# A change to a kernel

A Trainium2 kernel in raw Bass for eight cores. Each change is traced through the code before it is run; then its result is given, and at the end why.

## The inputs

From the reference program:

~~~python
D_MODEL = 1024
BATCH = 8
SEQ = 2048
DEPTH = 1
DEC_BATCH = 128
DEC_SEQ = 4
PAST_LEN = 16384
D_MIX = D_MODEL
D_CONV = D_MIX // 2
D_POOL = D_MIX - D_CONV
POOL_WINDOWS = (2, 4, 8, 16)
N_POOL_GROUPS = len(POOL_WINDOWS)
POOL_GC = D_POOL // N_POOL_GROUPS
POOL_MAX = max(POOL_WINDOWS)
CONV_W = 3
D_IN = 4 * D_CONV + 2 * D_POOL
EPS = 1e-6
def setup_inputs(seed: int = 0) -> dict:
    key = jax.random.key(seed)
    ks = jax.random.split(key, 12)
    f32 = jnp.float32
    x_prompt = jax.random.normal(ks[0], (BATCH, SEQ, D_MODEL), f32)
    x_sample = jax.random.normal(ks[1], (DEC_BATCH, DEC_SEQ, D_MODEL), f32)
    state_conv = jax.random.normal(ks[2], (DEPTH, DEC_BATCH, CONV_W - 1, D_CONV), f32)
    state_pool = jax.random.normal(ks[3], (DEPTH, DEC_BATCH, POOL_MAX - 1, D_POOL), f32)
    norm_g = 1.0 + 0.02 * jax.random.normal(ks[4], (DEPTH, D_MODEL), f32)
    w_in = jax.random.normal(ks[5], (DEPTH, D_MODEL, D_IN), f32) * D_MODEL ** -0.5
    conv_w = jax.random.normal(ks[6], (DEPTH, CONV_W, D_CONV), f32) * CONV_W ** -0.5
    pool_w = jax.random.normal(ks[7], (DEPTH, N_POOL_GROUPS, POOL_GC, POOL_GC), f32) * POOL_GC ** -0.5
    pool_scale = 1.0 + 0.02 * jax.random.normal(ks[8], (DEPTH, D_POOL), f32)
    w_out = jax.random.normal(ks[9], (DEPTH, D_MIX, D_MODEL), f32) * D_MIX ** -0.5
    final_g = 1.0 + 0.02 * jax.random.normal(ks[10], (D_MODEL,), f32)
    return {"x_prompt": x_prompt, "x_sample": x_sample,
            "state_conv": state_conv, "state_pool": state_pool,
            "norm_g": norm_g, "w_in": w_in, "conv_w": conv_w, "pool_w": pool_w,
            "pool_scale": pool_scale, "w_out": w_out, "final_g": final_g}
~~~

## The kernel

This version passes the check below.

~~~python
import contextlib
import numpy as np
import concourse.bass as bass
import concourse.mybir as mybir
from concourse.bass_utils import run_bass_kernel_spmd
F32 = mybir.dt.float32
BF16 = mybir.dt.bfloat16
AF = mybir.ActivationFunctionType
ALU = mybir.AluOpType
N_CORES = 8
D = 1024
NKC = 8
SEQ = 2048
NS = 16
TPOS = 4
EPS = 1e-6
COL_B, COL_C, COL_U, COL_ZA, COL_V, COL_ZB = 0, 512, 1024, 1536, 2048, 2560
COLS = {"b": COL_B, "c": COL_C, "u": COL_U, "za": COL_ZA, "v": COL_V, "zb": COL_ZB}
WINDOWS = (2, 4, 8, 16)
GS_DOWN = (3, 2, 1, 0)
S = 4
NXS = 8
W_PIECES = [[(COL_V + 128 * g, 128)] for g in GS_DOWN] + [[(COL_ZB + 256, 256)], [(COL_ZB, 256)]] + [
    [(COL_U + 128 * j, 128), (COL_C + 128 * j, 128), (COL_ZA + 128 * j, 128), (COL_B + 128 * j, 128)]
    for j in range(4)]
def _w_in_layout():
    off = 0
    table = {}
    rng = []
    for k, subs in enumerate(W_PIECES):
        p0 = off
        for (c0, n) in subs:
            for c in range(c0, c0 + n, 128):
                table[c] = (k, off + (c - c0), n)
            off += NKC * n
        rng.append((p0, off))
    return table, rng, off
W_TABLE, W_RNG, W_TOT = _w_in_layout()
class Count:
    def __init__(self, sem, keys):
        self.sem = sem
        self.keys = list(keys)
        self.number = {k: i + 1 for i, k in enumerate(self.keys)}
        self.raised = 0
    def n(self, key):
        return self.number[key]
    def up(self, key):
        assert self.keys[self.raised] == key, (self.keys[self.raised], key)
        self.raised += 1
        return self.sem
class Steps:
    def __init__(self, sem):
        self.sem = sem
        self.n = 0
    def up(self):
        self.n += 1
        return self.sem
class Engine:
    def __init__(self, e):
        self.e = e
        self.seen = {}
    def wait_ge(self, sem, value):
        if self.seen.get(sem.name, 0) < value:
            self.seen[sem.name] = value
            self.e.wait_ge(sem, value)
def build_program():
    nc = bass.Bass("TRN2", target_bir_lowering=False)
    def din(name, shape):
        return nc.dram_tensor(name, list(shape), F32, kind="ExternalInput")
    def dout(name, shape):
        return nc.dram_tensor(name, list(shape), F32, kind="ExternalOutput")
    xp = din("xp", [SEQ, D]).ap()
    xs_d = din("xs", [NS * TPOS, D]).ap()
    sp_d = din("sp", [128, 4, 15 * NS]).ap()
    ng_d = din("ng", [1, D]).ap()
    fg_d = din("fg", [128, D]).ap()
    win_d = din("w_in", [128, W_TOT]).ap()
    const_d = din("consts", [128, 16 + 8 * NS]).ap()
    pw_d = din("pw", [4, 128, 128]).ap().rearrange("g c d -> c g d")
    wout_d = din("w_out", [128, NKC * D]).ap()
    yp = dout("yp", [SEQ, D]).ap()
    ys_d = dout("ys", [NS * TPOS, D]).ap()
    ncp_d = dout("ncp", [128, 4, 2]).ap()
    npp_d = dout("npp", [128, 4, 15]).ap()
    ncs_d = dout("ncs", [128, 4, 2 * NS]).ap()
    nps_d = dout("nps", [128, 4, 15 * NS]).ap()
    with contextlib.ExitStack() as es:
        def sb(name, shape, dt=F32):
            return es.enter_context(nc.sbuf_tensor(name, list(shape), dt))
        def ps(name, shape, dt=F32):
            return es.enter_context(nc.psum_tensor(name, list(shape), dt))
        def sem(name):
            return es.enter_context(nc.semaphore(name))
        w_in = sb("w_in_bf", [128, W_TOT], BF16)
        w_out = sb("w_out_bf", [128, 2, NKC, 512], BF16)
        pw = sb("pw_bf", [128, 4, 128], BF16)
        gb = sb("gb", [128, D])
        fgb = sb("fgb", [128, D])
        consts = sb("consts_sb", [128, 16 + 8 * NS])
        cw = consts[:, 0:12]
        psc = consts[:, 12:16]
        sc = consts[:, 16:16 + 8 * NS].rearrange("p (j n) -> p j n", j=4)
        ident_bf = sb("ident_bf", [128, 128], BF16)
        invcnt = sb("invcnt", [128, 16])
        neghalf = sb("neghalf", [128, 1])
        ones = sb("ones_row", [1, 128])
        tmpfix = sb("tmpfix", [128, 16])
        xt = [sb(f"xt{i}", [128, D]) for i in range(NXS)]
        xt_s = sb("xt_s", [128, D])
        xsb = [sb(f"xsb{i}", [128, D], BF16) for i in range(2)]
        hT = [sb(f"hT{i}", [128, NKC, 512], BF16) for i in range(2)]
        hT_s = sb("hT_s", [128, NKC, 64], BF16)
        NSUB = 17
        ssx = sb("ssx", [128, NSUB])
        rx = sb("rx", [128, NSUB])
        ssh = sb("ssh", [128, NSUB])
        rh = sb("rh", [128, NSUB])
        sa = [sb(f"sa{i}", [128, 512]) for i in range(2)]
        Ab = [sb(f"A{i}", [128, 512]) for i in range(2)]
        sa_s = sb("sa_s", [128, 64])
        Ab_s = sb("Ab_s", [128, 64])
        cu_ext = sb("cu_ext", [128, 4, 514])
        cu_ext_s = sb("cu_ext_s", [128, 4, 96])
        v_ext = sb("v_ext", [128, 4, 527])
        v_ext_s = sb("v_ext_s", [128, 4, 304])
        sbz = [sb(f"sbz{g}", [128, 512]) for g in range(4)]
        sbz_s = sb("sbz_s", [128, 4, 64])
        wsb = {w: sb(f"s{w}buf", [128, 527]) for w in WINDOWS}
        pooled = [sb(f"pooled{g}", [128, 512], BF16) for g in range(4)]
        pooledS = [sb(f"pooledS{g}", [128, 64], BF16) for g in range(4)]
        mix = sb("mix", [128, NKC, 512], BF16)
        mix_s = sb("mix_s", [128, NKC, 64], BF16)
        junk = sb("junk", [128, D], BF16)
        pT = ps("pT", [128, 1024], BF16)
        pP = [ps(f"pP{i}", [128, 512]) for i in range(4)]
        pW = ps("pW", [128, 512])
        pO = [ps("pO0", [128, 512]), ps("pO1", [128, 512])]
        gain_row = hT[1][0:1, 0:4, :].rearrange("p k t -> p (k t)").bitcast(F32)
        pT3 = pT[:].rearrange("p (k t) -> p k t", k=NKC)
        first_banks = [[pT[:, 0:512], pO[0].bitcast(BF16)[:, 0:512]],
                       [pW.bitcast(BF16)[:, 0:512], pO[1].bitcast(BF16)[:, 0:512]]]
        def first_bank(gs, h):
            return first_banks[gs % 2][h].rearrange("p (k t) -> p k t", k=4)
        def rows(gs):
            return 64 if gs == 16 else 128
        def xtile(gs):
            return xt_s if gs == 16 else xt[gs % NXS]
        def ntok(b):
            return 64 if b == S else 512
        def unit(b):
            return 16 if b == S else 1
        def hT_of(b):
            return hT_s if b == S else hT[b % 2]
        def mix_of(b):
            return mix_s if b == S else mix
        def pooled_of(b, g):
            return pooledS[g] if b == S else pooled[g]
        def cu(b, j, lo, hi):
            return cu_ext_s[:, j, lo:hi] if b == S else cu_ext[:, j, lo:hi]
        def vx(b, g, lo, hi):
            return v_ext_s[:, g, lo:hi] if b == S else v_ext[:, g, lo:hi]
        def v_new(b, g):
            return vx(b, g, 15 * unit(b), 15 * unit(b) + ntok(b))
        def cu_new(b, j):
            return cu(b, j, 2 * unit(b), 2 * unit(b) + ntok(b))
        def sbz_of(b, g):
            return sbz_s[:, g, :] if b == S else sbz[g][:, :]
        def sa_of(b, j):
            return sa_s[:, :] if b == S else sa[j % 2][:, :]
        def A_of(b, j):
            return Ab_s[:, :] if b == S else Ab[j % 2][:, :]
        GROUP = {0: (0, S), 1: (1,), 2: (2,), 3: (3,)}
        CHUNKS = []
        for b in range(4):
            CHUNKS += [(x, "v", g) for x in GROUP[b] for g in GS_DOWN]
            CHUNKS += [(x, "zb", g) for g in GS_DOWN for x in GROUP[b]]
            for j in range(4):
                CHUNKS += [(x, kind, j) for kind in ("u", "c", "za", "b") for x in GROUP[b]]
        PLACE = {c: i for i, c in enumerate(CHUNKS)}
        SUBS = [0, 1, 2, 3, 16] + list(range(4, 16))
        OUTS = [0, 1, 2, 3, 16] + list(range(4, 16))
        UNITS = {0: [(gs, h) for h in range(2) for gs in OUTS[:5]]}
        for b in range(1, 4):
            UNITS[b] = [(gs, h) for gs in range(4 * b, 4 * b + 4) for h in range(2)]
        ALL_UNITS = UNITS[0] + UNITS[1] + UNITS[2] + UNITS[3]
        HALVES = [(gs, h) for gs in range(4) for h in range(2)] + [16] + list(range(4, 16))
        BG = [(x, g) for b in range(4) for x in GROUP[b] for g in GS_DOWN]
        BJ = [(x, j) for b in range(4) for j in range(4) for x in GROUP[b]]
        PB = [(b, g) for b in range(4) for g in GS_DOWN]
        PJ = [(b, j) for b in range(4) for j in range(4)]
        SQ = ["warm"] + [("x", gs) for gs in SUBS[:5]] + [("x", gs) for gs in range(4, 8)]
        SQ += [("h", gs) for gs in OUTS[:5]]
        SQ += [("x", gs) for gs in range(8, 12)] + [("h", gs) for gs in range(4, 8)]
        SQ += [("x", gs) for gs in range(12, 16)] + [("h", gs) for gs in range(8, 16)]
        pe_g = Count(sem("pe_g"), range(2))
        pe_tr = Count(sem("pe_tr"), HALVES)
        pe_ch = Count(sem("pe_ch"), CHUNKS)
        pe_pw = Count(sem("pe_pw"), PB[:4] + [(S, "all")] + PB[4:])
        pe_out = Count(sem("pe_out"), ALL_UNITS)
        a_sq = Count(sem("a_sq"), SQ)
        a_ev = Count(sem("a_ev"), SUBS)
        a_ch = Count(sem("a_ch"), [c for c in CHUNKS if c[1] in ("v", "zb", "u", "za")])
        a_t1 = Count(sem("a_t1"), BJ)
        d_init = Count(sem("d_init"), ["zeros", "halo"])
        d_sc = Count(sem("d_sc"), ["in"])
        d_g = Count(sem("d_g"), [0, 1])
        d_xs = Count(sem("d_xs"), HALVES)
        d_ev = Count(sem("d_ev"), range(4))
        d_ch = Count(sem("d_ch"), [c for c in CHUNKS if c[1] in ("c", "b")])
        d_pl = Count(sem("d_pl"), BG)
        d_vr = Count(sem("d_vr"), PB[:12])
        d_cr = Count(sem("d_cr"), PJ[:12])
        d_yb = Count(sem("d_yb"), BG)
        d_ya = Count(sem("d_ya"), BJ)
        d_th = Count(sem("d_th"), ALL_UNITS)
        d_ty = Count(sem("d_ty"), OUTS)
        d_own = Steps(sem("d_own"))
        p_id = Count(sem("p_id"), ["neghalf", "ones", "bf"])
        p_rx = Count(sem("p_rx"), SUBS)
        p_sum = Count(sem("p_sum"), BG)
        p_rh = Count(sem("p_rh"), OUTS)
        p_own = Steps(sem("p_own"))
        m_x = [sem(f"m_x{i}") for i in range(NXS)]
        m_xs = sem("m_xs")
        m_g = sem("m_g")
        m_fg = sem("m_fg")
        m_const = sem("m_const")
        m_sp = sem("m_sp")
        m_stout = sem("m_stout")
        m_pw = sem("m_pw")
        m_w = [sem(f"m_w{k}") for k in range(len(W_PIECES))]
        m_wo = [sem(f"m_wo{h}") for h in range(2)]
        m_y = [sem(f"m_y{i}") for i in range(NXS)]
        m_ys = sem("m_ys")
        def evac(chunk):
            return a_ch if chunk[1] in ("v", "zb", "u", "za") else d_ch
        def x_landed(gs):
            return (m_xs, 16) if gs == 16 else (m_x[gs % NXS], 16 * (gs // NXS + 1))
        def out_bank(gs, h):
            return pO[h] if OUTS.index(gs) % 2 == 0 else pP[2 + h]
        def last_in_bank(b, h):
            return [gs for gs in OUTS if OUTS.index(gs) % 2 == 1 and (gs // 4 == b or (b == 0 and gs == 16))][-1]
        out_banks = [pO[0], pO[1], pP[2], pP[3]]
        def block_of(gs):
            return 0 if gs == 16 else gs // 4
        def out_place(gs, h):
            return UNITS[block_of(gs)].index((gs, h)) % 4
        def out_bank(gs, h):
            return out_banks[out_place(gs, h)]
        def bank_before(gs, h):
            n = ALL_UNITS.index((gs, h))
            before = [u for u in ALL_UNITS[:n] if out_place(*u) == out_place(gs, h)]
            return before[-1] if before else None
        def last_in_bank(b, k):
            return [u for u in UNITS[b] if out_place(*u) == 2 + k][-1]
        block = es.enter_context(nc.Block())
        @block.tensor
        def _(t):
            pe = Engine(t)
            def spread_gain(i):
                pe.wait_ge(m_g, 16)
                pe.wait_ge(p_id.sem, p_id.n("ones"))
                t.matmul(pP[i][:, :], lhsT=ones[:, :], rhs=gain_row[:, i * 512:(i + 1) * 512], start=True,
                         stop=True).then_inc(pe_g.up(i), 1)
            def keep_busy(n):
                pe.wait_ge(d_init.sem, d_init.n("zeros"))
                for _ in range(n):
                    t.matmul(pP[3][:, :], lhsT=pooled[1][:, 0:128], rhs=pooled[0][:, :], start=True, stop=True)
            def first_transposes(gs):
                pe.wait_ge(p_id.sem, p_id.n("bf"))
                if gs >= 2:
                    pe.wait_ge(a_ev.sem, a_ev.n(gs - 2))
                    pe.wait_ge(d_ev.sem, d_ev.n(gs - 2))
                for h in range(2):
                    pe.wait_ge(d_xs.sem, d_xs.n((gs, h)))
                    for kc in range(4 * h, 4 * h + 4):
                        ins = t.transpose(out=first_bank(gs, h)[:, kc - 4 * h, :], in_=xsb[gs % 2][:, kc * 128:(kc + 1) * 128],
                                          identity=ident_bf[:, :])
                    ins.then_inc(pe_tr.up((gs, h)), 1)
            def transposes(gs, q):
                m = rows(gs)
                pe.wait_ge(d_xs.sem, d_xs.n(gs))
                if gs == 16:
                    pe.wait_ge(d_ev.sem, d_ev.n(2))
                pe.wait_ge(a_ev.sem, a_ev.n(gs) - 1)
                for kc in range(NKC):
                    ins = t.transpose(out=pT3[:, kc, 0:m], in_=xsb[q][0:m, kc * 128:(kc + 1) * 128],
                                      identity=ident_bf[0:m, 0:m])
                ins.then_inc(pe_tr.up(gs), 1)
            def project(b, kind, i):
                c = (b, kind, i)
                place = PLACE[c]
                n = ntok(b)
                bank = pP[place % 4]
                if place >= 4:
                    was = CHUNKS[place - 4]
                    pe.wait_ge(evac(was).sem, evac(was).n(was))
                elif place < 2:
                    pe.wait_ge(d_g.sem, d_g.n(place))
                if kind == "v" and i < 2 and b in (1, 2, 3):
                    pe.wait_ge(d_th.sem, d_th.n(last_in_bank(b - 1, 1 - i)))
                piece, off, width = W_TABLE[COLS[kind] + 128 * i]
                pe.wait_ge(m_w[piece], 16)
                if kind == "v":
                    for gs in ([16] if b == S else range(4 * b, 4 * b + 4)):
                        pe.wait_ge(a_ev.sem, a_ev.n(gs))
                        if gs < 4:
                            pe.wait_ge(d_ev.sem, d_ev.n(gs))
                for kc in range(NKC):
                    ins = t.matmul(bank[:, 0:n], lhsT=w_in[:, off + kc * width:off + kc * width + 128],
                                   rhs=hT_of(b)[:, kc, 0:n], start=(kc == 0), stop=(kc == NKC - 1))
                ins.then_inc(pe_ch.up(c), 1)
            def pool_map(b, g):
                pe.wait_ge(d_pl.sem, d_pl.n((b, g)))
                pe.wait_ge(m_pw, 16)
                if (b, g) != (0, 3):
                    before = (S, 0) if (b, g) == (1, 3) else PB[PB.index((b, g)) - 1]
                    pe.wait_ge(d_yb.sem, d_yb.n(before))
                t.matmul(pW[:, :], lhsT=pw[:, g, :], rhs=pooled[g][:, :], start=True,
                         stop=True).then_inc(pe_pw.up((b, g)), 1)
            def pool_map_sample():
                pe.wait_ge(d_pl.sem, d_pl.n((S, 0)))
                pe.wait_ge(d_yb.sem, d_yb.n((0, 0)))
                for g in GS_DOWN:
                    ins = t.matmul(pW[:, g * 64:(g + 1) * 64], lhsT=pw[:, g, :], rhs=pooledS[g][:, :], start=True,
                                   stop=True)
                ins.then_inc(pe_pw.up((S, "all")), 1)
            def out_matmul(b, gs, h, i):
                m = rows(gs)
                c0 = 0 if gs == 16 else (gs % 4) * 128
                kc = (7, 6, 5, 4, 0, 1, 2, 3)[i]
                if kc >= 4:
                    pe.wait_ge(d_yb.sem, d_yb.n((b, kc - 4)))
                else:
                    pe.wait_ge(d_ya.sem, d_ya.n((b, kc)))
                if i == 0:
                    pe.wait_ge(m_wo[h], 16)
                    before = bank_before(gs, h)
                    if before:
                        pe.wait_ge(d_th.sem, d_th.n(before))
                    else:
                        pe.wait_ge(d_ev.sem, d_ev.n(3))
                    if out_place(gs, h) >= 2:
                        for x in GROUP[block_of(gs)]:
                            pe.wait_ge(a_ch.sem, a_ch.n((x, "za", 3)))
                            pe.wait_ge(d_ch.sem, d_ch.n((x, "b", 3)))
                ins = t.matmul(out_bank(gs, h)[0:m, :], lhsT=mix_of(b)[:, kc, c0:c0 + m], rhs=w_out[:, h, kc, :],
                               start=(i == 0), stop=(i == 7))
                if i == 7:
                    ins.then_inc(pe_out.up((gs, h)), 1)
            def project_out(gs, h):
                for i in range(8):
                    out_matmul(S if gs == 16 else gs // 4, gs, h, i)
            def project_out_first(b):
                for gs, h in UNITS[b][:2]:
                    for i in range(7):
                        out_matmul(b, gs, h, i)
                for gs, h in UNITS[b][:2]:
                    out_matmul(b, gs, h, 7)
            keep_busy(5)
            spread_gain(0)
            spread_gain(1)
            keep_busy(4)
            first_transposes(0)
            keep_busy(3)
            first_transposes(1)
            keep_busy(4)
            first_transposes(2)
            keep_busy(4)
            first_transposes(3)
            for g in GS_DOWN:
                project(0, "v", g)
                if g == 1:
                    transposes(16, 0)
            for g in GS_DOWN:
                project(S, "v", g)
            for g in GS_DOWN:
                project(0, "zb", g)
                project(S, "zb", g)
            for j in range(4):
                project(0, "u", j)
                project(S, "u", j)
                pool_map(0, 3 - j)
                for kind in ("c", "za", "b"):
                    project(0, kind, j)
                    project(S, kind, j)
            project_out_first(0)
            pool_map_sample()
            transposes(4, 1)
            project_out(2, 0)
            transposes(5, 0)
            project_out(3, 0)
            project_out(16, 0)
            project_out(0, 1)
            project_out(1, 1)
            transposes(6, 1)
            project_out(2, 1)
            transposes(7, 0)
            project_out(3, 1)
            project_out(16, 1)
            for b in range(1, 4):
                for g in GS_DOWN:
                    project(b, "v", g)
                for g in GS_DOWN:
                    project(b, "zb", g)
                for j in range(4):
                    project(b, "u", j)
                    pool_map(b, 3 - j)
                    for kind in ("c", "za", "b"):
                        project(b, kind, j)
                    if b < 3:
                        transposes(4 * b + 4 + j, (j + 1) % 2)
                project_out_first(b)
                for gs, h in UNITS[b][2:]:
                    project_out(gs, h)
        @block.scalar
        def _(t):
            act = Engine(t)
            def square(kind, gs):
                m = rows(gs)
                if kind == "x":
                    act.wait_ge(*x_landed(gs))
                else:
                    act.wait_ge(d_th.sem, d_th.n((gs, 1)))
                act.wait_ge(a_sq.sem, a_sq.n((kind, gs)) - 1)
                src = xtile(gs)
                dst = ssx if kind == "x" else ssh
                t.activation(out=junk[0:m, :], in_=src[0:m, :], func=AF.Square,
                             accum_out=dst[0:m, gs:gs + 1]).then_inc(a_sq.up((kind, gs)), 1)
            def first_evacuate(gs):
                act.wait_ge(pe_tr.sem, pe_tr.n((gs, 0)))
                t.activation(out=hT[0][:, 0:4, gs * 128:(gs + 1) * 128], in_=first_bank(gs, 0),
                             func=AF.Copy).then_inc(a_ev.up(gs), 1)
            def evacuate(gs):
                m = rows(gs)
                act.wait_ge(pe_tr.sem, pe_tr.n(gs))
                c0 = 0 if gs == 16 else (gs % 4) * 128
                dst = hT_of(S if gs == 16 else gs // 4)
                t.activation(out=dst[:, :, c0:c0 + m], in_=pT3[:, :, 0:m],
                             func=AF.Copy).then_inc(a_ev.up(gs), 1)
            def bank_of(c):
                return pP[PLACE[c] % 4][:, 0:ntok(c[0])]
            def take_v(b, g):
                c = (b, "v", g)
                act.wait_ge(pe_ch.sem, pe_ch.n(c))
                if b == 0:
                    act.wait_ge(d_init.sem, d_init.n("halo"))
                elif b != S:
                    act.wait_ge(d_vr.sem, d_vr.n((b - 1, g)))
                t.activation(out=v_new(b, g), in_=bank_of(c), func=AF.Copy).then_inc(a_ch.up(c), 1)
            def take_zb(b, g):
                c = (b, "zb", g)
                act.wait_ge(pe_ch.sem, pe_ch.n(c))
                if b not in (0, S):
                    act.wait_ge(d_yb.sem, d_yb.n((b - 1, g)))
                t.activation(out=sbz_of(b, g), in_=bank_of(c), func=AF.Silu).then_inc(a_ch.up(c), 1)
            def take_u(b, j):
                c = (b, "u", j)
                act.wait_ge(pe_ch.sem, pe_ch.n(c))
                if b == 0:
                    act.wait_ge(d_init.sem, d_init.n("halo"))
                elif b != S:
                    act.wait_ge(d_cr.sem, d_cr.n((b - 1, j)))
                t.activation(out=cu_new(b, j), in_=bank_of(c), func=AF.Copy).then_inc(a_ch.up(c), 1)
            def sa_A_free(b, j):
                if b == S:
                    return (S, j - 1) if j > 0 else None
                if j >= 2:
                    return (b, j - 2)
                return (b - 1, j + 2) if b > 0 else None
            def take_za(b, j):
                c = (b, "za", j)
                act.wait_ge(pe_ch.sem, pe_ch.n(c))
                if sa_A_free(b, j):
                    act.wait_ge(d_ya.sem, d_ya.n(sa_A_free(b, j)))
                t.activation(out=sa_of(b, j), in_=bank_of(c), func=AF.Silu).then_inc(a_ch.up(c), 1)
            def first_tap(b, j):
                act.wait_ge(d_ch.sem, d_ch.n((b, "c", j)))
                act.wait_ge(m_const, 16)
                if b == S:
                    act.wait_ge(d_sc.sem, d_sc.n("in"))
                if sa_A_free(b, j):
                    act.wait_ge(d_ya.sem, d_ya.n(sa_A_free(b, j)))
                t.activation(out=A_of(b, j), in_=cu(b, j, 0, ntok(b)), func=AF.Copy,
                             scale=cw[:, 3 * j:3 * j + 1]).then_inc(a_t1.up((b, j)), 1)
            act.wait_ge(p_id.sem, p_id.n("neghalf"))
            t.activation(out=junk[:, 0:1], in_=neghalf[:, 0:1], func=AF.Silu).then_inc(a_sq.up("warm"), 1)
            square("x", 0)
            square("x", 1)
            square("x", 2)
            first_evacuate(0)
            square("x", 3)
            first_evacuate(1)
            first_evacuate(2)
            first_evacuate(3)
            square("x", 16)
            for g in GS_DOWN:
                take_v(0, g)
                if g == 1:
                    evacuate(16)
            for g in GS_DOWN:
                take_v(S, g)
            for g in GS_DOWN:
                take_zb(0, g)
                take_zb(S, g)
            for j in range(4):
                take_u(0, j)
                take_u(S, j)
                first_tap(0, j)
                first_tap(S, j)
                take_za(0, j)
                take_za(S, j)
                if j == 2:
                    square("x", 4)
                    square("x", 5)
                elif j == 3:
                    square("x", 6)
            evacuate(4)
            square("x", 7)
            evacuate(5)
            square("h", 0)
            square("h", 1)
            evacuate(6)
            square("h", 2)
            evacuate(7)
            square("h", 3)
            square("h", 16)
            for b in range(1, 4):
                for g in GS_DOWN:
                    take_v(b, g)
                for g in GS_DOWN:
                    take_zb(b, g)
                    if b < 3 and g in (3, 1):
                        square("x", 4 * b + 4 + (0 if g == 3 else 1))
                for j in range(4):
                    take_u(b, j)
                    first_tap(b, j)
                    take_za(b, j)
                    if b < 3 and j < 2:
                        square("x", 4 * b + 6 + j)
                    if b < 3:
                        evacuate(4 * b + 4 + j)
                for s in range(4):
                    square("h", 4 * b + s)
        @block.vector
        def _(t):
            dve = Engine(t)
            def normalise(gs, q):
                m = rows(gs)
                dve.wait_ge(p_rx.sem, p_rx.n(gs))
                dve.wait_ge(pe_tr.sem, pe_tr.n((2, 1) if gs == 16 else (3, 1) if gs == 4 else 16 if gs == 5 else gs - 2))
                t.scalar_tensor_tensor(out=xsb[q][0:m, :], in0=xtile(gs)[0:m, :], scalar=rx[0:m, gs:gs + 1],
                                       in1=gb[0:m, :], op0=ALU.mult, op1=ALU.mult).then_inc(d_xs.up(gs), 1)
            def first_normalise(gs):
                dve.wait_ge(p_rx.sem, p_rx.n(gs))
                dve.wait_ge(d_g.sem, d_g.n(1))
                if gs >= 2:
                    dve.wait_ge(pe_tr.sem, pe_tr.n((gs - 2, 1)))
                for h in range(2):
                    cs = slice(h * 512, (h + 1) * 512)
                    t.scalar_tensor_tensor(out=xsb[gs % 2][:, cs], in0=xt[gs][:, cs], scalar=rx[:, gs:gs + 1],
                                           in1=gb[:, cs], op0=ALU.mult,
                                           op1=ALU.mult).then_inc(d_xs.up((gs, h)), 1)
            def first_evacuate(gs):
                dve.wait_ge(pe_tr.sem, pe_tr.n((gs, 1)))
                t.tensor_copy(out=hT[0][:, 4:8, gs * 128:(gs + 1) * 128],
                              in_=first_bank(gs, 1)).then_inc(d_ev.up(gs), 1)
            def pool_diff(b, g):
                w = WINDOWS[g]
                u = unit(b)
                dve.wait_ge(p_sum.sem, p_sum.n((b, g)))
                first = t.scalar_tensor_tensor(
                    out=pooled_of(b, g)[:, :], in0=wsb[w][:, 15 * u:15 * u + ntok(b)], scalar=1.0 / w,
                    in1=v_new(b, g), op0=ALU.mult, op1=ALU.subtract)
                if b != 0:
                    first.then_inc(d_pl.up((b, g)), 1)
                else:
                    first.then_inc(d_own.up(), 1)
                    dve.wait_ge(d_own.sem, d_own.n)
                    n = w - 1
                    t.tensor_tensor(out=tmpfix[:, 0:n], in0=wsb[w][:, 15:15 + n], in1=invcnt[:, 0:n],
                                    op=ALU.mult).then_inc(d_own.up(), 1)
                    dve.wait_ge(d_own.sem, d_own.n)
                    t.tensor_tensor(out=pooled[g][:, 0:n], in0=tmpfix[:, 0:n], in1=v_ext[:, g, 15:15 + n],
                                    op=ALU.subtract).then_inc(d_pl.up((b, g)), 1)
                if b < 3:
                    dve.wait_ge(d_pl.sem, d_pl.n((b, g)))
                    t.tensor_copy(out=v_ext[:, g, 0:15], in_=v_ext[:, g, 512:527]).then_inc(d_vr.up((b, g)), 1)
            def pool_out(b, g, bank, key):
                dve.wait_ge(pe_pw.sem, pe_pw.n(key))
                dve.wait_ge(a_ch.sem, a_ch.n((b, "zb", g)))
                dve.wait_ge(m_const, 16)
                t.scalar_tensor_tensor(out=mix_of(b)[:, 4 + g, :], in0=bank, scalar=psc[:, g:g + 1],
                                       in1=sbz_of(b, g), op0=ALU.mult, op1=ALU.mult).then_inc(d_yb.up((b, g)), 1)
            def bank_of(c):
                return pP[PLACE[c] % 4][:, 0:ntok(c[0])]
            def times_c(b, j):
                c = (b, "c", j)
                dve.wait_ge(pe_ch.sem, pe_ch.n(c))
                dve.wait_ge(a_ch.sem, a_ch.n((b, "u", j)))
                t.tensor_tensor(out=cu_new(b, j), in0=bank_of(c), in1=cu_new(b, j),
                                op=ALU.mult).then_inc(d_ch.up(c), 1)
            def conv(b, j):
                c = (b, "b", j)
                u = unit(b)
                n = ntok(b)
                A = A_of(b, j)
                dve.wait_ge(a_t1.sem, a_t1.n((b, j)))
                if b == S:
                    dve.wait_ge(d_sc.sem, d_sc.n("in"))
                t.scalar_tensor_tensor(out=A, in0=cu(b, j, u, u + n), scalar=cw[:, 3 * j + 1:3 * j + 2], in1=A,
                                       op0=ALU.mult, op1=ALU.add).then_inc(d_own.up(), 1)
                dve.wait_ge(d_own.sem, d_own.n)
                t.scalar_tensor_tensor(out=A, in0=cu(b, j, 2 * u, 2 * u + n), scalar=cw[:, 3 * j + 2:3 * j + 3],
                                       in1=A, op0=ALU.mult, op1=ALU.add).then_inc(d_own.up(), 1)
                dve.wait_ge(pe_ch.sem, pe_ch.n(c))
                dve.wait_ge(a_ch.sem, a_ch.n((b, "za", j)))
                t.tensor_tensor(out=sa_of(b, j), in0=bank_of(c), in1=sa_of(b, j),
                                op=ALU.mult).then_inc(d_ch.up(c), 1)
                dve.wait_ge(d_own.sem, d_own.n)
                dve.wait_ge(d_ch.sem, d_ch.n(c))
                t.tensor_tensor(out=mix_of(b)[:, j, :], in0=A, in1=sa_of(b, j),
                                op=ALU.mult).then_inc(d_ya.up((b, j)), 1)
                if b < 3:
                    t.tensor_copy(out=cu_ext[:, j, 0:2], in_=cu_ext[:, j, 512:514]).then_inc(d_cr.up((b, j)), 1)
            def residual(gs, h):
                m = rows(gs)
                x = xtile(gs)[0:m, h * 512:(h + 1) * 512]
                dve.wait_ge(pe_out.sem, pe_out.n((gs, h)))
                t.tensor_tensor(out=x, in0=out_bank(gs, h)[0:m, :], in1=x, op=ALU.add).then_inc(d_th.up((gs, h)), 1)
            def out_norm(gs):
                m = rows(gs)
                dve.wait_ge(p_rh.sem, p_rh.n(gs))
                dve.wait_ge(m_fg, 16)
                dve.wait_ge(a_sq.sem, a_sq.n(("h", gs)))
                t.scalar_tensor_tensor(out=xtile(gs)[0:m, :], in0=xtile(gs)[0:m, :], scalar=rh[0:m, gs:gs + 1],
                                       in1=fgb[0:m, :], op0=ALU.mult, op1=ALU.mult).then_inc(d_ty.up(gs), 1)
            t.memset(pooled[1][:, 0:128], 0.0)
            t.memset(pooled[0][:, :], 0.0).then_inc(d_init.up("zeros"), 1)
            t.memset(v_ext[:, :, 0:15], 0.0)
            t.memset(cu_ext[:, :, 0:2], 0.0)
            for i in range(16):
                ins = t.memset(invcnt[:, i:i + 1], 1.0 / (i + 1))
            ins.then_inc(d_init.up("halo"), 1)
            for i in range(2):
                dve.wait_ge(pe_g.sem, pe_g.n(i))
                t.tensor_copy(out=gb[:, i * 512:(i + 1) * 512], in_=pP[i][:, :]).then_inc(d_g.up(i), 1)
            first_normalise(0)
            for gs in range(3):
                first_normalise(gs + 1)
                first_evacuate(gs)
            first_evacuate(3)
            normalise(16, 0)
            dve.wait_ge(m_const, 16)
            t.tensor_copy(out=cu_ext_s[:, :, 0:2 * NS], in_=sc).then_inc(d_sc.up("in"), 1)
            for g in GS_DOWN:
                pool_diff(0, g)
            for j in range(4):
                pool_out(0, 3 - j, pW[:, :], (0, 3 - j))
                times_c(0, j)
                times_c(S, j)
                conv(0, j)
                conv(S, j)
                if j == 2:
                    for g in GS_DOWN:
                        pool_diff(S, g)
            normalise(4, 1)
            normalise(5, 0)
            residual(0, 0)
            residual(1, 0)
            for g in GS_DOWN:
                pool_out(S, g, pW[:, g * 64:(g + 1) * 64], (S, "all"))
            residual(2, 0)
            normalise(6, 1)
            residual(3, 0)
            normalise(7, 0)
            residual(16, 0)
            residual(0, 1)
            residual(1, 1)
            out_norm(0)
            residual(2, 1)
            out_norm(1)
            residual(3, 1)
            out_norm(2)
            residual(16, 1)
            out_norm(3)
            out_norm(16)
            for b in range(1, 4):
                for g in GS_DOWN:
                    pool_diff(b, g)
                if b < 3:
                    normalise(4 * b + 4, 1)
                for j in range(4):
                    pool_out(b, 3 - j, pW[:, :], (b, 3 - j))
                    times_c(b, j)
                    conv(b, j)
                    if b < 3 and j < 3:
                        normalise(4 * b + 5 + j, j % 2)
                for s in range(4):
                    residual(4 * b + s, 0)
                    residual(4 * b + s, 1)
                    if s > 0:
                        out_norm(4 * b + s - 1)
                out_norm(4 * b + 3)
        @block.gpsimd
        def _(t):
            pool = Engine(t)
            def w_piece(k):
                lo, hi = W_RNG[k]
                t.dma_start(out=w_in[:, lo:hi], in_=win_d[:, lo:hi]).then_inc(m_w[k], 16)
            def w_out_half(h):
                t.dma_start(out=w_out[:, h, :, :].rearrange("p k c -> p (k c)"),
                            in_=wout_d[:, h * NKC * 512:(h + 1) * NKC * 512]).then_inc(m_wo[h], 16)
            def rstd(kind, gs):
                m = rows(gs)
                src, dst, done = (ssx, rx, p_rx) if kind == "x" else (ssh, rh, p_rh)
                pool.wait_ge(a_sq.sem, a_sq.n((kind, gs)))
                t.tensor_scalar(out=dst[0:m, gs:gs + 1], in0=src[0:m, gs:gs + 1], scalar1=1.0 / D, scalar2=EPS,
                                op0=ALU.mult, op1=ALU.add).then_inc(p_own.up(), 1)
                pool.wait_ge(p_own.sem, p_own.n)
                t.tensor_tensor(out=dst[0:m, gs:gs + 1], in0=dst[0:m, gs:gs + 1], in1=neghalf[0:m, :],
                                op=ALU.pow).then_inc(done.up(gs), 1)
            def window_sums(b, g):
                w = WINDOWS[g]
                u = unit(b)
                need = {w: 15}
                ww = w
                while ww > 2:
                    need[ww // 2] = need[ww] - ww // 2
                    ww //= 2
                hi = 15 * u + ntok(b)
                pool.wait_ge(a_ch.sem, a_ch.n((b, "v", g)))
                if b == S:
                    pool.wait_ge(m_sp, 16)
                for ww in sorted(need):
                    lo = need[ww] * u
                    sh = ww // 2
                    last = BG.index((b, g))
                    used = [k for k in BG[:last] if WINDOWS[k[1]] == ww]
                    if used:
                        pool.wait_ge(d_pl.sem, d_pl.n(used[-1]))
                    if p_own.n:
                        pool.wait_ge(p_own.sem, p_own.n)
                    if last:
                        pool.wait_ge(p_sum.sem, last)
                    if ww == 2:
                        in0, in1 = vx(b, g, lo, hi), vx(b, g, lo - u, hi - u)
                    else:
                        in0, in1 = wsb[sh][:, lo:hi], wsb[sh][:, lo - sh * u:hi - sh * u]
                    ins = t.tensor_tensor(out=wsb[ww][:, lo:hi], in0=in0, in1=in1, op=ALU.add)
                    ins.then_inc(p_sum.up((b, g)) if ww == w else p_own.up(), 1)
            t.memset(neghalf[:], -0.5).then_inc(p_id.up("neghalf"), 1)
            t.memset(ones[:], 1.0).then_inc(p_id.up("ones"), 1)
            t.memset(ident_bf[:], 0.0).then_inc(p_own.up(), 1)
            pool.wait_ge(p_own.sem, p_own.n)
            t.affine_select(out=ident_bf[:], in_=ident_bf[:], compare_op=ALU.not_equal, fill=1.0, base=0,
                            pattern=[[-1, 128]], channel_multiplier=1).then_inc(p_id.up("bf"), 1)
            pool.wait_ge(p_id.sem, p_id.n("neghalf"))
            rstd("x", 0)
            w_piece(0)
            rstd("x", 1)
            w_piece(1)
            rstd("x", 2)
            w_piece(2)
            w_piece(3)
            rstd("x", 3)
            w_piece(4)
            w_piece(5)
            w_piece(6)
            t.dma_start(out=pw[:], in_=pw_d).then_inc(m_pw, 16)
            rstd("x", 16)
            w_piece(7)
            w_piece(8)
            w_piece(9)
            for g in GS_DOWN:
                window_sums(0, g)
            w_out_half(0)
            w_out_half(1)
            for g in GS_DOWN:
                window_sums(S, g)
            for gs in range(4, 8):
                rstd("x", gs)
            for gs in OUTS[:5]:
                rstd("h", gs)
            for b in range(1, 4):
                for g in GS_DOWN:
                    window_sums(b, g)
                if b < 3:
                    for s in range(4):
                        rstd("x", 4 * b + 4 + s)
                for s in range(4):
                    rstd("h", 4 * b + s)
        @block.sync
        def _(t):
            sp = Engine(t)
            def load_x(gs):
                if gs == 16:
                    t.dma_start(out=xt_s[0:64, :], in_=xs_d[:, :]).then_inc(m_xs, 16)
                    return
                if gs >= NXS:
                    sp.wait_ge(m_y[gs % NXS], 16)
                t.dma_start(out=xt[gs % NXS][:, :], in_=xp[gs * 128:(gs + 1) * 128, :]).then_inc(m_x[gs % NXS], 16)
            def store_y(gs):
                m = rows(gs)
                sp.wait_ge(d_ty.sem, d_ty.n(gs))
                dst = ys_d[:, :] if gs == 16 else yp[gs * 128:(gs + 1) * 128, :]
                t.dma_start(out=dst, in_=xtile(gs)[0:m, :]).then_inc(m_ys if gs == 16 else m_y[gs % NXS], 16)
            t.dma_start(out=gain_row, in_=ng_d).then_inc(m_g, 16)
            for gs in (0, 1, 2, 3, 16):
                load_x(gs)
            t.dma_start(out=consts[:], in_=const_d).then_inc(m_const, 16)
            t.dma_start(out=v_ext_s[:, :, 0:240], in_=sp_d).then_inc(m_sp, 16)
            sp.wait_ge(m_w[6], 16)
            load_x(4)
            load_x(5)
            sp.wait_ge(m_w[7], 16)
            load_x(6)
            load_x(7)
            t.dma_start(out=fgb[:], in_=fg_d).then_inc(m_fg, 16)
            store_y(0)
            store_y(1)
            load_x(8)
            store_y(2)
            load_x(9)
            store_y(3)
            load_x(10)
            store_y(16)
            load_x(11)
            sp.wait_ge(a_ch.sem, a_ch.n((S, "v", 0)))
            sp.wait_ge(m_sp, 16)
            t.dma_start(out=nps_d, in_=v_ext_s[:, :, 64:304]).then_inc(m_stout, 16)
            sp.wait_ge(d_ch.sem, d_ch.n((S, "c", 3)))
            t.dma_start(out=ncs_d, in_=cu_ext_s[:, :, 64:96]).then_inc(m_stout, 16)
            store_y(4)
            store_y(5)
            load_x(12)
            store_y(6)
            load_x(13)
            store_y(7)
            load_x(14)
            load_x(15)
            for gs in range(8, 12):
                store_y(gs)
            sp.wait_ge(a_ch.sem, a_ch.n((3, "v", 0)))
            t.dma_start(out=npp_d, in_=v_ext[:, :, 512:527]).then_inc(m_stout, 16)
            sp.wait_ge(d_ch.sem, d_ch.n((3, "c", 3)))
            t.dma_start(out=ncp_d, in_=cu_ext[:, :, 512:514]).then_inc(m_stout, 16)
            for gs in range(12, 16):
                store_y(gs)
            sp.wait_ge(m_stout, 16 * 4)
            sp.wait_ge(m_ys, 16)
            for k in range(NXS):
                sp.wait_ge(m_y[k], 16 * 2)
            t.nop()
    return nc
_NC_CACHE = {}
def _piece_major(w, pieces):
    outs = []
    for subs in pieces:
        for (c0, n) in subs:
            outs.append(w[:, c0:c0 + n].reshape(NKC, 128, n).transpose(1, 0, 2).reshape(128, NKC * n))
    return np.ascontiguousarray(np.concatenate(outs, axis=1))
def kernel(x_prompt, x_sample, state_conv, state_pool, norm_g, w_in, conv_w, pool_w, pool_scale, w_out, final_g):
    f = np.float32
    x_prompt = np.asarray(x_prompt, f); x_sample = np.asarray(x_sample, f)
    state_conv = np.asarray(state_conv, f); state_pool = np.asarray(state_pool, f)
    w_in2 = _piece_major(np.asarray(w_in, f)[0], W_PIECES)
    w_out2 = _piece_major(np.asarray(w_out, f)[0], [[(0, 512)], [(512, 512)]])
    ng = np.ascontiguousarray(np.asarray(norm_g, f)[0].reshape(1, D))
    fg = np.ascontiguousarray(np.broadcast_to(np.asarray(final_g, f), (128, D)))
    cw = np.ascontiguousarray(np.asarray(conv_w, f)[0].T.reshape(4, 128, 3).transpose(1, 0, 2).reshape(128, 12))
    psc = np.ascontiguousarray(np.asarray(pool_scale, f)[0].reshape(4, 128).T)
    pw = np.ascontiguousarray(np.asarray(pool_w, f)[0])
    if "nc" not in _NC_CACHE:
        _NC_CACHE["nc"] = build_program()
    nc = _NC_CACHE["nc"]
    in_maps = []
    for c in range(N_CORES):
        sl = slice(NS * c, NS * (c + 1))
        in_maps.append({
            "xp": np.ascontiguousarray(x_prompt[c]),
            "xs": np.ascontiguousarray(x_sample[sl].transpose(1, 0, 2).reshape(NS * TPOS, D)),
            "consts": np.ascontiguousarray(np.concatenate(
                [cw, psc, state_conv[0, sl].reshape(NS, 2, 4, 128).transpose(3, 2, 1, 0).reshape(128, 8 * NS)], axis=1)),
            "sp": np.ascontiguousarray(state_pool[0, sl].reshape(NS, 15, 4, 128).transpose(3, 2, 1, 0).reshape(128, 4, 15 * NS)),
            "ng": ng, "fg": fg, "w_in": w_in2, "pw": pw, "w_out": w_out2,
        })
    res = run_bass_kernel_spmd(nc, in_maps, core_ids=list(range(N_CORES)))
    R = res.results
    y_prompt = np.stack([R[c]["yp"] for c in range(N_CORES)], axis=0).astype(f)
    y_sample = np.concatenate(
        [R[c]["ys"].reshape(TPOS, NS, D).transpose(1, 0, 2) for c in range(N_CORES)], axis=0).astype(f)
    ncp = np.stack([R[c]["ncp"].transpose(2, 1, 0).reshape(2, 512) for c in range(N_CORES)], axis=0)[None].astype(f)
    npp = np.stack([R[c]["npp"].transpose(2, 1, 0).reshape(15, 512) for c in range(N_CORES)], axis=0)[None].astype(f)
    ncs = np.concatenate([R[c]["ncs"].reshape(128, 4, 2, NS).transpose(3, 2, 1, 0).reshape(NS, 2, 512)
                          for c in range(N_CORES)], axis=0)[None].astype(f)
    nps = np.concatenate([R[c]["nps"].reshape(128, 4, 15, NS).transpose(3, 2, 1, 0).reshape(NS, 15, 512)
                          for c in range(N_CORES)], axis=0)[None].astype(f)
    return (y_prompt, y_sample, ncp, npp, ncs, nps)
~~~

## The check

Each version is built for the chip and then run in the instruction-level simulator with its race detector on. The run must end, and the outputs must be finite and agree with the reference within bounds. A version can fail by a data race, a semaphore race, a deadlock, NaN or inf, wrong values, a read of memory that it has not written, or a refusal by the build. The simulator fills memory that was never written with NaN and refuses most reads of bytes that still belong to an earlier tile.

## Change 1, to the kernel above

~~~diff
--- before.py
+++ after.py
@@ -198,12 +198,12 @@
         pe_pw = Count(sem("pe_pw"), PB[:4] + [(S, "all")] + PB[4:])
         pe_out = Count(sem("pe_out"), ALL_UNITS)
         a_sq = Count(sem("a_sq"), SQ)
+        a_g = Count(sem("a_g"), [0, 1])
         a_ev = Count(sem("a_ev"), SUBS)
         a_ch = Count(sem("a_ch"), [c for c in CHUNKS if c[1] in ("v", "zb", "u", "za")])
         a_t1 = Count(sem("a_t1"), BJ)
         d_init = Count(sem("d_init"), ["zeros", "halo"])
         d_sc = Count(sem("d_sc"), ["in"])
-        d_g = Count(sem("d_g"), [0, 1])
         d_xs = Count(sem("d_xs"), HALVES)
         d_ev = Count(sem("d_ev"), range(4))
         d_ch = Count(sem("d_ch"), [c for c in CHUNKS if c[1] in ("c", "b")])
@@ -295,8 +295,6 @@
                 if place >= 4:
                     was = CHUNKS[place - 4]
                     pe.wait_ge(evac(was).sem, evac(was).n(was))
-                elif place < 2:
-                    pe.wait_ge(d_g.sem, d_g.n(place))
                 if kind == "v" and i < 2 and b in (1, 2, 3):
                     pe.wait_ge(d_th.sem, d_th.n(last_in_bank(b - 1, 1 - i)))
                 piece, off, width = W_TABLE[COLS[kind] + 128 * i]
@@ -310,6 +308,20 @@
                     ins = t.matmul(bank[:, 0:n], lhsT=w_in[:, off + kc * width:off + kc * width + 128],
                                    rhs=hT_of(b)[:, kc, 0:n], start=(kc == 0), stop=(kc == NKC - 1))
                 ins.then_inc(pe_ch.up(c), 1)
+            def first_columns(g, h):
+                c = (0, "v", g)
+                piece, off, width = W_TABLE[COL_V + 128 * g]
+                pe.wait_ge(m_w[piece], 16)
+                pe.wait_ge(a_g.sem, a_g.n(PLACE[c]))
+                pe.wait_ge(d_xs.sem, d_xs.n((0, 1)))
+                pe.wait_ge(a_ev.sem, a_ev.n(2 * h + 1))
+                pe.wait_ge(d_ev.sem, d_ev.n(2 * h + 1))
+                cs = slice(256 * h, 256 * h + 256)
+                for kc in range(NKC):
+                    ins = t.matmul(pP[PLACE[c]][:, cs], lhsT=w_in[:, off + kc * width:off + kc * width + 128],
+                                   rhs=hT[0][:, kc, cs], start=(kc == 0), stop=(kc == NKC - 1))
+                if h == 1:
+                    ins.then_inc(pe_ch.up(c), 1)
             def pool_map(b, g):
                 pe.wait_ge(d_pl.sem, d_pl.n((b, g)))
                 pe.wait_ge(m_pw, 16)
@@ -365,10 +377,13 @@
             keep_busy(3)
             first_transposes(1)
             keep_busy(4)
+            first_columns(3, 0)
+            first_columns(2, 0)
             first_transposes(2)
-            keep_busy(4)
             first_transposes(3)
-            for g in GS_DOWN:
+            first_columns(3, 1)
+            first_columns(2, 1)
+            for g in (1, 0):
                 project(0, "v", g)
                 if g == 1:
                     transposes(16, 0)
@@ -427,6 +442,9 @@
                 dst = ssx if kind == "x" else ssh
                 t.activation(out=junk[0:m, :], in_=src[0:m, :], func=AF.Square,
                              accum_out=dst[0:m, gs:gs + 1]).then_inc(a_sq.up((kind, gs)), 1)
+            def take_gain(i):
+                act.wait_ge(pe_g.sem, pe_g.n(i))
+                t.activation(out=gb[:, i * 512:(i + 1) * 512], in_=pP[i][:, :], func=AF.Copy).then_inc(a_g.up(i), 1)
             def first_evacuate(gs):
                 act.wait_ge(pe_tr.sem, pe_tr.n((gs, 0)))
                 t.activation(out=hT[0][:, 0:4, gs * 128:(gs + 1) * 128], in_=first_bank(gs, 0),
@@ -486,7 +504,9 @@
             act.wait_ge(p_id.sem, p_id.n("neghalf"))
             t.activation(out=junk[:, 0:1], in_=neghalf[:, 0:1], func=AF.Silu).then_inc(a_sq.up("warm"), 1)
             square("x", 0)
+            take_gain(0)
             square("x", 1)
+            take_gain(1)
             square("x", 2)
             first_evacuate(0)
             square("x", 3)
@@ -553,13 +573,16 @@
                                        in1=gb[0:m, :], op0=ALU.mult, op1=ALU.mult).then_inc(d_xs.up(gs), 1)
             def first_normalise(gs):
                 dve.wait_ge(p_rx.sem, p_rx.n(gs))
-                dve.wait_ge(d_g.sem, d_g.n(1))
                 if gs >= 2:
                     dve.wait_ge(pe_tr.sem, pe_tr.n((gs - 2, 1)))
                 for h in range(2):
                     cs = slice(h * 512, (h + 1) * 512)
+                    if gs == 0:
+                        dve.wait_ge(pe_g.sem, pe_g.n(h))
+                    else:
+                        dve.wait_ge(a_g.sem, a_g.n(h))
                     t.scalar_tensor_tensor(out=xsb[gs % 2][:, cs], in0=xt[gs][:, cs], scalar=rx[:, gs:gs + 1],
-                                           in1=gb[:, cs], op0=ALU.mult,
+                                           in1=pP[h][:, :] if gs == 0 else gb[:, cs], op0=ALU.mult,
                                            op1=ALU.mult).then_inc(d_xs.up((gs, h)), 1)
             def first_evacuate(gs):
                 dve.wait_ge(pe_tr.sem, pe_tr.n((gs, 1)))
@@ -642,9 +665,6 @@
             for i in range(16):
                 ins = t.memset(invcnt[:, i:i + 1], 1.0 / (i + 1))
             ins.then_inc(d_init.up("halo"), 1)
-            for i in range(2):
-                dve.wait_ge(pe_g.sem, pe_g.n(i))
-                t.tensor_copy(out=gb[:, i * 512:(i + 1) * 512], in_=pP[i][:, :]).then_inc(d_g.up(i), 1)
             first_normalise(0)
             for gs in range(3):
                 first_normalise(gs + 1)
@@ -756,8 +776,9 @@
             t.affine_select(out=ident_bf[:], in_=ident_bf[:], compare_op=ALU.not_equal, fill=1.0, base=0,
                             pattern=[[-1, 128]], channel_multiplier=1).then_inc(p_id.up("bf"), 1)
             pool.wait_ge(p_id.sem, p_id.n("neghalf"))
+            pool.wait_ge(*x_landed(0))
+            w_piece(0)
             rstd("x", 0)
-            w_piece(0)
             rstd("x", 1)
             w_piece(1)
             rstd("x", 2)
@@ -806,14 +827,17 @@
                 dst = ys_d[:, :] if gs == 16 else yp[gs * 128:(gs + 1) * 128, :]
                 t.dma_start(out=dst, in_=xtile(gs)[0:m, :]).then_inc(m_ys if gs == 16 else m_y[gs % NXS], 16)
             t.dma_start(out=gain_row, in_=ng_d).then_inc(m_g, 16)
-            for gs in (0, 1, 2, 3, 16):
+            for gs in range(4):
                 load_x(gs)
+            sp.wait_ge(m_w[0], 16)
+            load_x(16)
             t.dma_start(out=consts[:], in_=const_d).then_inc(m_const, 16)
+            sp.wait_ge(m_w[3], 16)
             t.dma_start(out=v_ext_s[:, :, 0:240], in_=sp_d).then_inc(m_sp, 16)
-            sp.wait_ge(m_w[6], 16)
+            sp.wait_ge(m_w[7], 16)
             load_x(4)
             load_x(5)
-            sp.wait_ge(m_w[7], 16)
+            sp.wait_ge(m_w[8], 16)
             load_x(6)
             load_x(7)
             t.dma_start(out=fgb[:], in_=fg_d).then_inc(m_fg, 16)
~~~

### Trace

1. The diff, hunk by hunk.
 - Semaphores: `d_g` (DVE) goes, and `a_g` (ACT, keys 0 and 1) comes in.
 - `project` loses the `elif place < 2` wait on `d_g`.
 - `first_columns(g, h)` is new. It writes 256-column halves of `pP[0]` and `pP[1]`, reads `hT[0]` and `w_in`, and raises `pe_ch`.
 - PE order: the halves of v 3 and v 2 surround `first_transposes(2)` and `(3)`. One `keep_busy(4)` goes. The loop shrinks to `(1, 0)`.
 - ACT: `take_gain(i)` copies `pP[i]` to `gb` and raises `a_g`. It is called after `square("x", 0)` and after `square("x", 1)`.
 - DVE: `first_normalise(0)` reads `pP[h]` directly, and later tiles read `gb` after `a_g`. The two copies to `gb` go.
 - Pool: it waits `x_landed(0)`, and `w_piece(0)` moves before `rstd("x", 0)`.
 - Sync: `load_x(16)` waits `m_w[0]`, `sp_d` waits `m_w[3]`, and the later waits move to `m_w[7]` and `m_w[8]`.

2. Names and counts. `PLACE[(0,"v",3)]` is 0 and `PLACE[(0,"v",2)]` is 1, so `a_g.n(PLACE[c])` gives 1 and 2. `take_gain(0)` and `take_gain(1)` raise in that order. `pe_ch` is raised by `first_columns(3,1)`, `first_columns(2,1)`, then `project` for 1 and 0, which is the order of `CHUNKS`. No use of `d_g` remains: `project`, `first_normalise` and the copy loop each lose theirs.

3. Operands. `take_gain` is ACT reading fp32 PSUM and writing fp32 SBUF. The `scalar_tensor_tensor` of tile 0 has `xt[0]` in SBUF and only `pP[h]` in PSUM. Its scalar `rx` is in SBUF, and both SBUF operands start at partition 0. One PSUM tensor input is within the limit, so the operands are legal.

4. `gb`: who writes it before the first read? ACT writes 0:512 and 512:1024. The first reader is `first_normalise(1)`, with `dve.wait_ge(a_g.sem, a_g.n(h))` per half. Later `normalise` calls follow on the same engine, after a wait for `a_g` 2. Closed. Every access to `xsb[0]` and `xsb[1]` keeps its old `pe_tr` waits.

5. The PE overwrite of `pP[0]` and `pP[1]`. The readers are ACT (`take_gain`) and DVE (tile 0). `first_columns` waits `a_g.n(0)` = 1 or `a_g.n(1)` = 2, and `d_xs.n((0, 1))` = 2, which is DVE's second half. Both readers of each bank are finished before the overwrite. Closed by those two waits.

6. Accumulation in one bank: does the second half's `start=True` hurt the first half? For bank 0, h=0 runs kc 0 to 7 on columns 0:256 and completes. Then h=1 starts on 256:512. The Trainium skill's page on PSUM says `first_mm` clears written-bits over the bank but leaves the data. The first half receives no more additions, so its sums stay. Between the halves PE writes only `pP[1]` and the transpose banks. ACT reads bank 0 only after `pe_ch`. Closed.

7. `hT[0]` for the halves. h=0 reads columns 0:256, written for tiles 0 and 1. The waits are `a_ev.n(1)` = 2 and `d_ev.n(1)` = 2. h=1 waits for 4 of each. Writes of columns 256 and up need `pe_tr((2, …))`, raised by PE after the h=0 matmuls in its order. Closed. `w_in` pieces 0 and 1 are awaited by `m_w`.

8. Deadlock at the start. PE before `first_transposes(2)` needs `m_w[0]`, `m_w[1]`, and tiles 0 and 1 evacuated.
 - Pool issues piece 0 after x tile 0 lands, and piece 1 after `rstd("x", 1)`, which needs `square("x", 1)`.
 - ACT runs square 0, gain 0 (needs `pe_g` 1), square 1, gain 1, square 2, evacuate 0, square 3, evacuate 1.
 - DVE runs normalise 0, 1, evacuate 0, normalise 2 (needs `pe_tr((0, 1))`), evacuate 1.
 None of these needs `first_transposes(2)`. Closed.

9. Sync order. `m_w[0]` needs only x tile 0, loaded before that wait. `m_w[3]` follows `rstd("x", 2)`. `m_w[7]` follows `rstd("x", 16)`, whose input load was issued earlier. `m_w[8]` comes directly after piece 7. `m_sp` is needed by Pool only in `window_sums(S, …)`, after pieces 7 to 9. The loads of x 4 to 7 precede no wait that PE's first block needs. No cycle.

10. Pool's wait on `m_x[0]` ≥ 16: can another increment meet it? The second one is `load_x(8)`, which waits on `m_y[0]`. That follows `store_y(0)`, which needs `p_rh(0)`, raised later in Pool's own queue. The wait is over by then. Closed.

11. ACT and DVE on `pP[0]`. PE raises `pe_g` 1 after writing bank 0. ACT then does `take_gain(0)`: `act.wait_ge(pe_g.sem, pe_g.n(i))` and a read of all 512 columns on 128 partitions. DVE for tile 0 does `dve.wait_ge(pe_g.sem, pe_g.n(h))` and reads `in1=pP[h][:, :]`, the same bank and the same quadrants. Is there any wait between the two? DVE's `p_rx.n(0)` comes from Pool's `rstd("x", 0)`, which waits on `a_sq` of `("x", 0)`, raised before `take_gain(0)` on ACT. So DVE depends on ACT only up to the instruction before the gain copy. DVE waits for `a_g` only when `gs` is not 0, and ACT does not wait for `d_xs`. Nothing orders the two reads.

12. The same question for `pP[1]`. ACT reads it after `square("x", 1)`, and DVE reads it in the second half of tile 0. ACT waits `pe_g` 2 and DVE waits `pe_g` 2. These too are unordered.

13. Does a pair of reads matter? The Trainium skill's page on PSUM says that two engines on one bank and quadrant at once raise `PSUM_COLLISION`, ScalarE read with VectorE read included, and that colliding readers mostly get wrong data. Elsewhere the code keeps these engines apart, by bank in the first transposes and by chunk in `pP`. `first_banks` gives ACT `pT` or `pW` and DVE `pO[0]` or `pO[1]`, and each `pP` chunk has one evacuating engine through `evac`. Before the change only DVE read the gain banks.

14. Can the timing separate them in practice? After square 0, Pool does two small operations with a wait between, while ACT copies 512 columns. The skill gives about 186 ns + 0.833 ns per element for such an ACT copy, near 0.6 µs. DVE's first half may start within or near that time, and ACT also has square 1 before its second copy. Separation would rest on timing and not on any wait.

15. Weighing. Counts, accumulation, overwrites and queue order all close. The one fault is the unordered pair of ACT and DVE reads on bank `pP[0]`, repeated on `pP[1]`: a PSUM bank conflict, met at the very start. The doubt is whether the detector counts two reads as a conflict. If it does not, nothing else was found to stop the run. The forecast is a data race through the bank conflict.

Verdict before the run: it fails with a data race (chance of passing: 30 in 100).

### Result

The version failed with a data race.

~~~text
PsumBankConflict: PSUM bank conflict (core 0): DVE READ(pP0) and the earlier Activation READ(pP0) both use PSUM bank 1, partitions 0-31, and nothing orders them: the earlier instruction is Activation instruction #3 and engine DVE is only synchronized with Activation instructions through #2.
Prior Instruction I-1727 : ACT Activation out=[dt.float32@gb_set:[[1024, 128], [1, 512]]] in=[dt.float32@pP0_set:[[512, 128], [1, 512]], 0, 1, 0] func=ActivationFunctionType.Copy  update:S[a_g]++1
Current Instruction I-2140 : DVE TensorScalarPtr out=[dt.bfloat16@xsb0_set:[[1024, 128], [1, 512]]] in=[dt.float32@xt0_set:[[1024, 128], [1, 512]], dt.float32@rx_set:[[17, 128], [1, 1]], dt.float32@pP0_set:[[512, 128], [1, 512]]] op0=AluOpType.mult reverse0=False op1=AluOpType.mult reverse1=False apply_transpose=False is_tensor_scalar_addr=False is_scalar_tensor_tensor=True is_tensor_tensor_scan=False negate_second_output=False  update:S[d_xs]++1
~~~

## Trying a fix

Steps 11 and 12 found this. In the message, Activation #3 is `take_gain(0)` reading `pP0`, and DVE knows of ACT only through #2, `square("x", 0)`. A wait for `d_xs` in `take_gain` orders both banks and keeps DVE's direct read of tile 0.

~~~diff
--- before.py
+++ after.py
@@ -445,4 +445,5 @@
             def take_gain(i):
                 act.wait_ge(pe_g.sem, pe_g.n(i))
+                act.wait_ge(d_xs.sem, d_xs.n((0, i)))
                 t.activation(out=gb[:, i * 512:(i + 1) * 512], in_=pP[i][:, :], func=AF.Copy).then_inc(a_g.up(i), 1)
             def first_evacuate(gs):
~~~

`d_xs` reaches 1 and 2 when DVE has finished reading `pP[0]` and `pP[1]`, so each ACT copy follows DVE's read of its bank. The risk is a cycle: DVE's tile 0 needs `pe_g` and `p_rx` 1, and the latter needs only `square("x", 0)`, which ACT issues before either copy. No count changes. Steps 5 to 10 still hold, so a hidden second fault is the main doubt. Chance of passing: 93 in 100.

The patched version passed the check.

The run confirms that with `act.wait_ge(d_xs.sem, d_xs.n((0, i)))` the check passes; the patched version was not run on a chip. The patch cures the fault. It gives up the overlap of the reads, and ACT's `square("x", 1)` now queues behind DVE's first half.

## Why change 1 failed

The deciding rule comes from the Trainium skill's PSUM page: two engines on one bank and quadrant must be ordered, reads included. That page measures errors and wrong data for ScalarE and VectorE reads that overlap, so on a chip such a pair can give a wrong result. Whether these two reads overlap there was not run. In the original kernel DVE alone copied the gain banks to `gb`, so each bank had one reader.

The trace in hindsight. The forecast was right, and step 11 decided it. Step 12's second pair, on `pP[1]`, is also real; the patched version orders both pairs with the new `d_xs` wait. The result settles the doubt in step 15: the detector does count two reads as a conflict. Step 9 is too broad in one sentence. At least two of the loads of x 4 to 7 are needed by PE's block 0: ACT runs `square("x", 4)` and `square("x", 5)` before `take_u(0, 3)`, and PE's `project(0, "za", 3)` waits for that chunk. Its conclusion stands, since those two loads wait for `m_w[7]`, and piece 7 needs from ACT no more than `square("x", 16)`, which comes earlier in ACT's queue. Steps 5, 6, 7 and 10, on the overwrites, the accumulation, `hT[0]` and `m_x[0]`, hold.

To carry over. When a change lets a second engine read a PSUM bank, in the same quadrants, that one engine used to read, look for waits that order the two readers, directly or through other engines; a shared wait on the producer does not order them.
